# Hybrid trunk: stick-breaking attention, pooling, gated FFN and recurrent layers

A Trainium2 kernel in Tile, and a series of changes to it. Each change is traced through the code, then its result is given.

For its products with weights the kernel splits each fp32 operand into a high and a low float32r part, and `mm3` sums three products per block in PSUM. In the first phase `g_sample` walks pages of cached keys and values, and between its units it draws work from `fill`, a chain of generators for projections, pooling, prompt attention and the output projection. There the PE keeps the order in which the code issues its matmuls, while the other engines are scheduled as their inputs and slots become ready. Tiles share slots by tag: eight each for `xh` and `xl`, three for `whl`, nineteen for `q`, seven for `s`, and, in the first phase, two PSUM slots each for `d`, `z` and `t`. Later phases run FFN and recurrent layers, with `Residual` doing residual sums and normalisation.

## The inputs

The reference program's inputs, by name, type and shape:

~~~text
x_prompt: float32 [1, 512, 1024]
x_sample: float32 [8, 8, 1024]
cache_sb_k: float32 [1, 160, 128, 8, 64]
cache_sb_v: float32 [1, 160, 128, 8, 64]
page_table: int32 [8, 16]
state_pool: float32 [1, 8, 15, 512]
state_lru_conv: float32 [1, 8, 3, 1024]
state_lru_h: float32 [1, 8, 1024]
state_ffn_conv: float32 [2, 8, 2, 2816]
meta_tokens: float32 [16, 1024]
sb_w_in: float32 [1, 1024, 2048]
sb_logit_bias: float32 [1, 8]
sb_w_out: float32 [1, 1024, 1024]
pool_w: float32 [1, 4, 128, 128]
pool_scale: float32 [1, 512]
lru_w_in: float32 [1, 1024, 2048]
lru_conv_w: float32 [1, 4, 1024]
lru_conv_b: float32 [1, 1024]
lru_w_a: float32 [1, 8, 128, 128]
lru_b_a: float32 [1, 1024]
lru_w_x: float32 [1, 8, 128, 128]
lru_b_x: float32 [1, 1024]
lru_lambda: float32 [1, 1024]
lru_w_out: float32 [1, 1024, 1024]
ffn_w_up: float32 [2, 1024, 5632]
ffn_conv_w: float32 [2, 3, 2816]
ffn_conv_b: float32 [2, 2816]
ffn_w_down: float32 [2, 2816, 1024]
ln_g: float32 [2, 2, 1024]
ln_b: float32 [2, 2, 1024]
~~~

## The kernel

This version passes the check below. Parts that the changes do not touch are left out, as marked.

~~~python
from contextlib import ExitStack, nullcontext
from collections import deque
from functools import partial
from itertools import chain
import concourse.bass as bass
import concourse.tile as tile
from concourse import mybir
from concourse._compat import with_exitstack
F32 = mybir.dt.float32
F32R = mybir.dt.float32r
BF16 = mybir.dt.bfloat16
I32 = mybir.dt.int32
AF = mybir.ActivationFunctionType
OP = mybir.AluOpType
PSUM = bass.MemoryType.PSUM
D = 1024
KB = 8
NMETA, SEQ = 16, 512
TP = NMETA + SEQ
NS, TS = 8, 8
T = TP + NS * TS
HEADS, HD = 8, 64
PAGE, NPAGES = 128, 16
FFN = 2816
FB = FFN // 128
LGROUPS = ((0, 3), (3, 8))
GROUPS = ((0, 8), (8, 16), (16, 22))
CW = 296
CH = ((0, CW), (CW, T))
SKIP = 14
CH2 = ((SKIP, CW), (CW, T))
ALPHA = 4.0 ** 0.25
EPS = 1e-5
NEG = -1e30
ORDER = ('w0 r0 r1 r2 r3 p0 g0 p1 B01 g1 r4 p2 r5 p3 E01 B23 g2 g3 w1 p4 r6 p5 E23 B45 r7 g4 p6 g5 p7 E45 B67 g6 g7 E67 '
         'o0 o1 o2 o3 o4 o5 o6 o7')
NR = 2
HPS, HPN, HP = 400, 200, 10
KEPT = 3
LAG = 2
STEP = 3.5
HQ, EP = 19, 14
PRO = 6
JOINT = 4
WINDOWS = (2, 4, 8, 16)
CTX = 15
BW = 3 + TP + NS * 11
XW = TP + NS * (1 + TS)
CX = ((0, XW // 2), (XW // 2, XW))
_SM = {}
# ... lines 51 to 55 left out
NSM = _n
_CN = {}
# ... lines 58 to 61 left out
NCN = _n
@with_exitstack
def trunk(ctx: ExitStack, tc: tile.TileContext, I, O):
    nc = tc.nc
    pe, act, dve, pool, sp = nc.tensor, nc.scalar, nc.vector, nc.gpsimd, nc.sync
    con = ctx.enter_context(tc.tile_pool(name="con", bufs=1))
    wp = ctx.enter_context(tc.tile_pool(name="wp", bufs=3))
    xo = ctx.enter_context(tc.tile_pool(name="xo", bufs=8))
    hq = ctx.enter_context(tc.tile_pool(name="hq", bufs=HQ))
    lp = ctx.enter_context(tc.tile_pool(name="lp", bufs=1))
    sm = con.tile([128, NSM], F32, name="sm")
    ident = con.tile([128, 128], F32, name="ident")
    pti = con.tile([1, NS * NPAGES], I32, name="pti")
    nhb = con.tile([128, 10], F32, name="nhb")
    def smc(k, i):
        a = _SM[k][0] + i
        return sm[:, a:a + 1]
    def smr(k):
        return sm[:, _SM[k][0]:_SM[k][1]]
    zero = con.tile([128, 1], F32, name="zero")
    dve.memset(zero, 0.0)
    junk = con.tile([128, 1], F32, name="junk")
    ones = con.tile([128, 128], F32, name="ones")
    dve.memset(ones, 1.0 / D)
    def split(h, l, src, le=None):
        act.activation(h, src, AF.Copy)
        (le or dve).tensor_tensor(l, src, h.bitcast(F32), op=OP.subtract)
    wcfg = {"n": 0, "pools": [(wp, "whl")], "dma": sp}
    def weights(src, nk, le=None, parts=1, between=None):
        raw = wp.tile([128, 1024], F32, tag="wraw", name="wraw", bufs=2)
        wpool, tag = wcfg["pools"][wcfg["n"] % len(wcfg["pools"])]
        wcfg["n"] += 1
        w = wpool.tile([128, 2, 1024], F32R, tag=tag, name="whl")
        step = nk * 128 // parts
        for i in range(parts):
            if len(src.shape) == 3:
                wcfg["dma"].dma_start(raw[:, :nk * 128].rearrange("p (b n) -> p b n", b=src.shape[1]), src)
            else:
                wcfg["dma"].dma_start(raw[:, i * step:i * step + step], src[:, i * step:i * step + step])
        for i in range(parts):
            c = slice(i * step, i * step + step)
            split(w[:, 0, c], w[:, 1, c], raw[:, c], le)
            if between is not None:
                between(i)
        return w
    def mm3(ps, w, xh, xl, lo, hi, nk, k0=0, k1=None):
        n = 3 * k0
        k1 = nk if k1 is None else k1
        for wi, x in ((0, xh), (1, xh), (0, xl)):
            for k in range(k0, k1):
                s = slice(k * 128, (k + 1) * 128)
                pe.matmul(ps, lhsT=w[:, wi, s], rhs=x[k][:, lo:hi],
                          start=(n == 0), stop=(n == 3 * nk - 1))
                n += 1
    def blk(name, dt=F32):
        return hq.tile([128, T], dt, tag="q", name=name)
    def pairA(pfx, i, n=T):
        return (xo.tile([128, XW], F32R, tag="xh", name=f"{pfx}h{i}")[:, :n],
                xo.tile([128, XW], F32R, tag="xl", name=f"{pfx}l{i}")[:, :n])
    def tilesA(pfx):
        t = [pairA(pfx, i) for i in range(KB)]
        return [a for a, _ in t], [b for _, b in t]
    def tilesB(pfx):
        return ([blk(f"{pfx}h{i}", F32R) for i in range(KB)], [blk(f"{pfx}l{i}", F32R) for i in range(KB)])
    rr = {0: [lp.tile([128, CW], F32, name=f"r0_{m}") for m in range(KB)]}
    psum, lpool = {}, {0: lp}
    class Residual:
        def __init__(self, wsrc, nk, ih, il, gain, ln, last=False, chunks=CH, keep=3):
            self.__dict__.update(wsrc=wsrc, nk=nk, ih=ih, il=il, gain=gain, ln=ln, last=last, chunks=chunks, keep=keep)
            self.w = {}
            self.pend = deque()
            self.c, self.rest, self.first, self.s, self.dev = {}, {}, {}, {}, {}
            self.xh = self.xl = None
        def x(self, ci, m):
            lo, hi = self.chunks[ci]
            return rr[ci][m][:, lo - CH[ci][0]:hi - CH[ci][0]]
        def lt(self, ci, tag):
            lo, hi = self.chunks[ci]
            tag += str(ci)
            return lpool[ci].tile([128, CH[ci][1] - CH[ci][0]], F32, tag=tag, name=tag, bufs=2 if tag[:2] == "sq" else 1)[:, :hi - lo]
        def ps(self, ci, name):
            lo, hi = self.chunks[ci]
            return psum["l"](name)[:, :hi - lo]
# ... lines 145 to 189 left out
        def finish(self, ci, prev):
            self.pend.append(prev)
            self.pend.append(partial(self.stats, ci))
            for m in range(KB):
                self.pend.append(partial(self.urgent, HPN, self.norm, ci, m))
        def urgent(self, n, f, *args):
            with tc.high_priority(n):
                f(*args)
# ... lines 198 to 222 left out
        def stats(self, ci):
            S1, S2 = self.c[ci]
            del self.s[ci]
            mu, q2 = self.ps(ci, "mu"), self.ps(ci, "q2")
            rest = self.rest[ci]
            for p, S, k in ((mu, S1, 0), (q2, S2, 1)):
                for i, r in enumerate([S] + [x[k] for x in rest]):
                    pe.matmul(p, lhsT=ones, rhs=r, start=i == 0, stop=i == len(rest))
            self.c[ci] = mu, q2
            self.urgent(HPS, self.deviation, ci, S1, S2)
        def deviation(self, ci, S1, S2):
            mu, q2 = self.c[ci]
            act.activation(S1, mu, AF.Square)
            act.activation(junk, mu[:, :1], AF.Abs_reciprocal_sqrt, scale=0.0, bias=ones[:, :1])
            self.dev[ci] = dve.scalar_tensor_tensor(S2, q2, EPS, S1, op0=OP.add, op1=OP.subtract)
            act.activation(S1, S2, AF.Abs_reciprocal_sqrt)
            t = self.lt(ci, "sq")
            dve.scalar_tensor_tensor(t, S1, -0.5, S1, op0=OP.mult, op1=OP.mult)
            dve.tensor_tensor(t, t, S2, op=OP.mult)
            dve.scalar_tensor_tensor(q2, t, 1.5, S1, op0=OP.add, op1=OP.mult)
            if not self.last and self.xh is None:
                self.xh, self.xl = tilesB("x")
        def norm(self, ci, m):
# ... lines 246 to 249 left out
            with tc.issue_after(self.dev[ci].ins):
                dve.tensor_tensor(x, x, mu, op=OP.subtract)
            dve.scalar_tensor_tensor(x, x, g, rs, op0=OP.mult, op1=OP.mult)
            act.activation(x, x, AF.Identity, bias=b)
            if self.last:
                sp.dma_start(O["y"][:, m, lo - SKIP:hi - SKIP], x)
            else:
                h = self.xh[m][:, lo:hi]
                act.activation(h, x, AF.Copy)
                pool.tensor_tensor(self.xl[m][:, lo:hi], x, h.bitcast(F32), op=OP.subtract)
        def pop(self, n=1):
            for _ in range(n):
                if self.pend:
                    self.pend.popleft()()
        def second(self):
            for k, _ in enumerate(self.mms(1)):
                if k == 0:
                    self.pop()
                elif k >= 2:
                    self.pop(1 if k < 12 else 2)
    with ExitStack() as c1:
        kvp = c1.enter_context(tc.tile_pool(name="kvp", bufs=3))
        p1 = c1.enter_context(tc.tile_pool(name="p1", bufs=1))
        tp = c1.enter_context(tc.tile_pool(name="tp", bufs=7))
        ps = c1.enter_context(tc.tile_pool(name="ps1", bufs=1, space=PSUM))
        def pst(tag, name):
            return ps.tile([128, 512], F32, tag=tag, name=name, bufs={"d": 2, "z": 2, "t": 2}.get(tag, 1))
        psum["d"] = partial(pst, "d")
        psum["l"] = partial(pst, "z")
        def tmp(name, dt=F32, n=T):
            return hq.tile([128, n], dt, tag="q", name=name)
        def small(name):
            return tp.tile([128, 257], F32, tag="s", name=name)
        xh, xl = tilesA("x")
        def load_x():
            lo, hi = CH[0]
            for i in range(KB):
                sp.dma_start(rr[0][i], I["xT"][:, i, lo:hi])
                split(xh[i][:, lo:hi], xl[i][:, lo:hi], rr[0][i])
        raw = wp.tile([128, 1024], F32, tag="wraw", name="wraw", bufs=2)
        w0 = wp.tile([128, 2, 1024], F32R, tag="whl", name="whl")
        xr = []
        for i in range(KB):
            if i % 2 == 0:
                sp.dma_start(raw[:, i * 128:i * 128 + 256], I["w_qk"][0][:, i * 128:i * 128 + 256])
            xr.append(tmp(f"xr{i}", n=T - CW))
            sp.dma_start(xr[i], I["xT"][:, i, CH[1][0]:])
        for i in range(KB):
            if i % 2 == 0:
                c = slice(i * 128, i * 128 + 256)
                split(w0[:, 0, c], w0[:, 1, c], raw[:, c])
            split(xh[i][:, CH[1][0]:], xl[i][:, CH[1][0]:], xr[i])
        wqk = [w0, weights(I["w_qk"][1], KB)]
        load_x()
# ... lines 304 to 309 left out
        cn = p1.tile([128, 66], F32, name="cn")
        sp.dma_start(cn, I["const"][:, _CN["inv"][0]:])
        mk = tmp("mk")
        sp.dma_start(mk[:, :464], I["const"][:, 128:592])
        mb = p1.tile([128, 128 + 464], BF16, name="mb")
# ... lines 315 to 320 left out
        def qk(m, ch, w):
            lo, hi = CH[ch]
            p = pst("d", "pqk")[:, :hi - lo]
            for k in (0, 4):
                mm3(p, w, xh, xl, lo, hi, KB, k, k + 4)
                if k == 0:
                    yield 1.5, 0.73
            if m < 4:
                act.activation(qT[m][:, lo:hi], p, AF.Copy)
            else:
                act.activation(kT[m - 4][:, lo:hi], p, AF.Copy)
                if ch == 0:
                    sp.dma_start(O["kT"][:, m - 4, :], kT[m - 4])
            yield 1.5, 0.73
        order = [(0, 1)]
        for m in range(1, KB):
# ... lines 337 to 345 left out
        for b in range(2):
            t = p1.tile([128, 4, 4, 32], F32, name=f"qb{b}")
# ... lines 348 to 354 left out
        qt = p1.tile([128, 4, 32], F32, name="qt")
# ... lines 356 to 360 left out
        qz = [[p1.tile([128, 128], F32, name=f"qz{h2}_{i}") for i in range(2)] for h2 in range(2)]
# ... lines 362 to 364 left out
        ots = p1.tile([128, 4, 80], F32, name="ots")
        st = {}
        def weigh(z, n, bias, nbias, carry, new):
            sg = new("sg")
            kp = new("kp")
            act.activation(sg[:, :n], z[:, :n], AF.Sigmoid, bias=bias, scale=0.125)
            act.activation(kp[:, :n], z[:, :n], AF.Sigmoid, bias=nbias, scale=-0.125)
            dve.tensor_tensor_scan(kp[:, n - 1::-1], kp[:, n - 1::-1], zero.to_broadcast([128, n]),
                                   1.0 if carry is None else carry, op0=OP.mult, op1=OP.add)
            if carry is None:
                dve.tensor_tensor(sg[:, :n - 1], sg[:, :n - 1], kp[:, 1:n], op=OP.mult)
            else:
# ... lines 377 to 379 left out
        def g_v():
            v.extend(hq.tile([128, 512], F32, tag="q", name=f"v{i}") for i in range(5))
            for half in range(2):
                w = [weights(I["w_v"][2 * half + i], KB) for i in range(2)]
                for i in range(5):
                    n = 128 if i < 4 else T - SEQ
                    p = pst("d", "pv")[:n, :256]
                    j = 0
                    for k in range(KB):
                        s = slice((k % 4) * 256, (k % 4 + 1) * 256)
                        for x, wi in ((xh, 0), (xl, 0), (xh, 1)):
                            pe.matmul(p, lhsT=x[k][:, i * 128:i * 128 + n], rhs=w[k // 4][:, wi, s],
                                      start=(j == 0), stop=(j == 3 * KB - 1))
                            j += 1
                    act.activation(v[i][:n, half * 256:(half + 1) * 256], p, AF.Copy)
                    if half == 1:
                        sp.dma_start(O["v"][i * 128:i * 128 + n, :], v[i][:n, :])
                    yield 2.6, 0.6
            st["v"] = True
        def g_qk():
            for m in range(KB - KEPT, KB):
                yield from qk(m, 0, wqk[m])
        def g_pool():
            pout = p1.tile([128, 4, 1 + NS, CTX], F32, name="pout")
            sp.dma_start(pout[:, :, 1:, :], I["st_pool"])
            dd = {}
            for g in (3, 2, 1, 0):
                w = weights(I["w_u"][g], KB)
                if g == 0:
                    wpl = weights(I["w_pool"], 4)
                W = WINDOWS[g]
                ue = [tmp(f"ue{g}"), small(f"us{g}")]
                nP = CTX + TP
                nS = NS * (CTX + TS)
                pool.memset(ue[0][:, :CTX], 0.0)
                us = ue[1][:, :nS].rearrange("p (s n) -> p s n", s=NS)
                pool.tensor_copy(us[:, :, :CTX], pout[:, g, 1:, :])
                for lo, hi in CH:
                    p = pst("d", "pu")[:, :hi - lo]
                    mm3(p, w, xh, xl, lo, hi, KB, 0, 4)
                    yield 1.5, 0.73
                    mm3(p, w, xh, xl, lo, hi, KB, 4, 8)
                    e = min(hi, TP)
                    act.activation(ue[0][:, CTX + lo:CTX + e], p[:, :e - lo], AF.Copy)
                    if hi > TP:
                        act.activation(us[:, :, CTX:], p[:, TP - lo:].rearrange("p (s n) -> p s n", s=NS), AF.Copy)
                    yield 1.5, 0.73
                pool.tensor_copy(pout[:, g, 0, :], ue[0][:, nP - CTX:nP])
                pool.tensor_copy(pout[:, g, 1:, :], us[:, :, TS:])
                d = ue[0]
                for part, n in ((0, nP), (1, nS)):
                    s = ue[part]
                    step = 1
                    while step < W:
                        s2 = (small if part else tmp)(f"s{g}_{part}_{step}")
                        dve.tensor_tensor(s2[:, step * 2 - 1:n], s[:, step * 2 - 1:n], s[:, step - 1:n - step],
                                          op=OP.add)
                        s = s2
                        step *= 2
                    if part == 0:
                        m = small(f"pm{g}")
                        dve.tensor_tensor(m[:, :16], s[:, CTX:CTX + 16], cn[:, g * 16:g * 16 + 16], op=OP.mult)
                        dve.tensor_tensor(m[:, :16], m[:, :16], ue[0][:, CTX:CTX + 16], op=OP.subtract)
                        dve.scalar_tensor_tensor(d[:, CTX:n], s[:, CTX:n], 1.0 / W, ue[0][:, CTX:n],
                                                 op0=OP.mult, op1=OP.subtract)
                        dve.tensor_copy(d[:, CTX:CTX + 16], m[:, :16])
                    else:
                        sv = s[:, :n].rearrange("p (s n) -> p s n", s=NS)[:, :, CTX:]
                        ds = p1.tile([128, NS * TS], F32, name=f"ds{g}")
                        dve.scalar_tensor_tensor(ds.rearrange("p (s n) -> p s n", s=NS), sv, 1.0 / W,
                                                 us[:, :, CTX:], op0=OP.mult, op1=OP.subtract)
                dd[g] = d, ds
            sp.dma_start(O["pool"], pout)
            oh, ol = st["o"] = tilesA("o")
            def parts(g):
                d, ds = dd[g]
                dh, dl = tmp(f"dh{g}", F32R), tmp(f"dl{g}", F32R)
                split(dh[:, :TP], dl[:, :TP], d[:, CTX:CTX + TP])
                split(dh[:, TP:], dl[:, TP:], ds)
                return g, dh, dl
            nxt = parts(3)
            for g in (2, 1, 0, None):
                g0, dh, dl = nxt
                if g is not None:
                    nxt = parts(g)
                yield 0.0
                for lo, hi in CH:
                    p = pst("d", "pp")[:, :hi - lo]
                    j = 0
                    for wi, x in ((0, dh), (0, dl), (1, dh)):
                        pe.matmul(p, lhsT=wpl[:, wi, g0 * 128:g0 * 128 + 128], rhs=x[:, lo:hi],
                                  start=(j == 0), stop=(j == 2))
                        j += 1
                    sc = smc("psc", g0)
                    act.activation(oh[4 + g0][:, lo:hi], p, AF.Copy, scale=sc)
                    dve.scalar_tensor_tensor(ol[4 + g0][:, lo:hi], p, sc, oh[4 + g0][:, lo:hi].bitcast(F32),
                                             op0=OP.mult, op1=OP.subtract)
                yield 0.8
        def g_prompt():
            oh, ol = st["o"]
            acc, zq, aq = {}, deque(), deque()
            def zs(c, i, h2):
                h, n = 2 * c + h2, 128 * (i + 1)
                rows = slice(h2 * 64, h2 * 64 + 64)
                q = qz[h2][i % 2]
                pool.tensor_copy(q[rows, :], qT[c][rows, i * 128:n])
                z = pst("z", "zp")
                pe.matmul(z[:, :n], lhsT=q, rhs=kT[c][:, :n], start=True, stop=False)
                pe.matmul(z[:, i * 128:n], lhsT=idb, rhs=cmb, start=False, stop=True)
                return weigh(z, n, smc("hb", h), nhb[:, h:h + 1], None, tmp)[0]
            def tr(c, i, h2, a):
                n = 128 * (i + 1)
                t = pst("t", "tpp")
                for k in range(i + 1):
                    pe.transpose(t[:, k * 128:k * 128 + 128], a[:, k * 128:k * 128 + 128], ident)
                A = p1.tile([128, 512], F32, tag="at", name=f"at{c}_{i}_{h2}", bufs=4)
                act.activation(A[:, :n], t[:, :n], AF.Copy)
                return A
            def av(c, i, at):
                if i == 0:
                    acc[c] = pst("op", "op")
                o, n = acc[c], 128 * (i + 1)
                for k in range(i + 1):
                    for h2 in range(2):
                        h = 2 * c + h2
                        pe.matmul(o[h2 * 64:h2 * 64 + 64, i * 128:n], lhsT=v[k][:, h * 64:h * 64 + 64],
                                  rhs=at[h2][:, k * 128:k * 128 + 128], start=(k == 0), stop=(k == i))
                if i == 3:
                    split(oh[c][:, :SEQ], ol[c][:, :SEQ], o)
            steps = [(c, i, h2) for c in range(4) for i in range(4) for h2 in range(2)]
            for s in steps + [None] * (LAG + 3):
                if s is not None:
                    zq.append((s, zs(*s)))
                    yield 0.25 * (s[1] + 1)
                if len(zq) > LAG or (s is None and zq):
                    (c, i, h2), a = zq.popleft()
                    aq.append(((c, i), tr(c, i, h2, a)))
                    yield 0.12 * (i + 1)
                if len(aq) > 2 or (s is None and len(aq) > 1):
                    at = [aq.popleft(), aq.popleft()]
                    av(*at[0][0], [x[1] for x in at])
                    yield 0.3 * (at[0][0][1] + 1)
        def g_tail():
            z = pst("z", "zt")
            z2 = pst("z", "zt2")
            for c in range(4):
                pe.matmul(z[c * 32:c * 32 + 32, :], lhsT=qt[:, c, :], rhs=kT[c][:, :512], start=True, stop=True)
            for c in range(4):
                pe.matmul(z2[c * 32:c * 32 + 32, :16], lhsT=qt[:, c, :], rhs=kT[c][:, 512:TP],
                          start=True, stop=False)
            pe.matmul(z2[:, :16], lhsT=idb, rhs=tmb, start=False, stop=True)
            tb, tnb = smc("hbr", 1), nhb[:, 9:10]
            a2, carry = weigh(z2, 16, tb, tnb, None, small)
            a1, _ = weigh(z, 512, tb, tnb, carry, tmp)
            yield 0.6
            t = pst("t", "tt")
            for k in range(4):
                pe.transpose(t[:, k * 128:k * 128 + 128], a1[:, k * 128:k * 128 + 128], ident)
            an1 = tmp("an1")
            act.activation(an1[:, :512], t, AF.Copy)
            t = pst("t", "tt")
            pe.transpose(t[:16, :128], a2[:, :16], ident)
            an2 = small("an2")
            act.activation(an2[:16, :128], t[:16, :128], AF.Copy)
            yield 1.5, 0.73
            o = pst("op", "op")
            for k in range(5):
                for c in range(4):
                    l = an1[:, k * 128 + c * 32:k * 128 + c * 32 + 32] if k < 4 else an2[:16, c * 32:c * 32 + 32]
                    vv = v[k] if k < 4 else v[4][:16]
                    pe.matmul(o[c * 32:c * 32 + 32, :128], lhsT=l, rhs=vv[:, c * 128:c * 128 + 128],
                              start=(k == 0), stop=(k == 4))
            ot = small("ot")
            act.activation(ot[:, :128], o[:, :128], AF.Copy)
            t = pst("t", "tt")
            pe.transpose(t[:, :128], ot[:, :128], ident)
            tv = t[:, :128].rearrange("p (c h q) -> p c h q", c=4, h=2)
            for h2 in range(2):
                rows = slice(h2 * 64, h2 * 64 + 64)
                dve.tensor_copy(ots[rows, :, :16], tv[rows, :, h2, :])
            yield 2.0
        def g_out():
            st["res"] = Residual(I["w_o"], KB, *st["o"], ALPHA, 0, keep=2)
            yield from st["res"].mms(0)
        def g_sample():
            hp = partial(tc.high_priority, HP)
            sb, snb = smc("hbr", 0), nhb[:, 8:9]
            last = NPAGES // 2 - 1
            units = [(r, u) for r in range(4) for u in [None] + list(range(last, -1, -1))]
            paged = [x for x in units if x[1] is not None]
            carry, acc, kts, vts, an0 = {}, {}, {}, {}, {}
            page = {}
            def load(src, tiles, n):
# ... lines 573 to 575 left out
                t = tiles[r, u] = kvp.tile([128, 2, 2, 512], F32, tag=src, name=src)
                for b in range(2):
                    for j in range(2):
                        g = (2 * r + b) * NPAGES + 2 * u + j
                        if g not in page:
                            page[g] = nc.values_load(
                                pti[0:1, g:g + 1], engines=(mybir.EngineType.SP,), min_val=0,
                                max_val=I["ck"].shape[0] - 1,
                                skip_runtime_bounds_check_because="page ids index the pool")
                        pg = page[g] if src == "ck" else page.pop(g)
                        sp.dma_start(t[:, b, j, :], I[src][bass.ds(pg, 1)].rearrange("o p n -> (o p) n"))
            def logits(r, u):
                z = pst("z", "zs")
                if u is None:
                    for b in range(2):
                        for c in range(4):
                            pe.matmul(z[c * 32:c * 32 + 32, :80], lhsT=qb[b][:, c, r, :], rhs=kT[c][:, SEQ:T],
                                      start=(b == 0), stop=False)
                    pe.matmul(z[:, :80], lhsT=idb, rhs=smb[:, r * 80:r * 80 + 80], start=False, stop=True)
                    return z, 80
                kt = kts.pop((r, u))
                for b in range(2):
                    for c in range(4):
                        pe.matmul(z[c * 32:c * 32 + 32, :256].rearrange("p (j n) -> p j n", j=2),
                                  lhsT=qb[b][:, c, r, :], rhs=kt[:, b, :, c * 128:c * 128 + 128],
                                  start=(b == 0), stop=(b == 1))
                return z, 256
            def soften(r, z, n):
                a, carry[r] = weigh(z, n, sb, snb, carry.get(r), small)
                return a
            def transp(r, u, a):
                t = pst("t", "ts")
                an = small("an0" if u is None else "an")
                if u is None:
                    an0[r] = an
                    pe.transpose(t[:80, :128], a[:, :80], ident)
                    act.activation(an[:80, :128], t[:80, :128], AF.Copy)
                else:
                    for j in range(2):
                        pe.transpose(t[:, j * 128:j * 128 + 128], a[:, j * 128:j * 128 + 128], ident)
                    act.activation(an[:, :256], t[:, :256], AF.Copy)
                return an
            def weighted(r, u, an):
                if u == last:
                    acc[r] = pst("os", "av").rearrange("p (b n) -> p b n", b=2)[:, :, :128]
                av, vt = acc[r], vts.pop((r, u))
                for j in range(2):
                    for c in range(4):
                        pe.matmul(av[c * 32:c * 32 + 32], lhsT=an[:, j * 128 + c * 32:j * 128 + c * 32 + 32],
                                  rhs=vt[:, :, j, c * 128:c * 128 + 128],
                                  start=(u == last and j == 0), stop=False, skip_group_check=True)
                if u == 0:
                    for c in range(4):
                        for b in range(2):
                            pe.matmul(av[c * 32:c * 32 + 32, b, :], lhsT=an0[r][:80, c * 32:c * 32 + 32],
                                      rhs=v[4][:80, c * 128:c * 128 + 128], start=False, stop=(b == 1),
                                      skip_group_check=True)
# ... lines 633 to 637 left out
            def finish(r, os_):
                t = pst("t", "ts")
                pe.transpose(t[:, :128], os_[:, 128:256], ident)
                tv = t[:, :128].rearrange("p (c b h q) -> p c b h q", c=4, b=2, h=2)
                for h2 in range(2):
                    rows = slice(h2 * 64, h2 * 64 + 64)
                    dve.tensor_copy(ots[rows, :, 16 + r * 16:32 + r * 16].rearrange("p c (b q) -> p c b q", b=2),
                                    tv[rows, :, :, h2, :])
# ... lines 646 to 650 left out
            for k in range(-1, len(units) + 1):
                cur = units[k] if 0 <= k < len(units) else None
                nxt = units[k + 1] if k + 1 < len(units) else None
                prev = units[k - 1] if k >= 1 else None
                if prev is not None and prev[1] == 0:
                    while "v" not in st:
                        clk -= spend(next(fill))
                fin = None
                if nxt is not None:
                    if nxt[1] is not None:
                        load("ck", kts, nk)
                        load("cv", vts, nv)
                        nk, nv = nk + 1, nv + 1
                    with hp():
                        z = logits(*nxt)
                if prev is not None and prev[1] is not None:
                    with hp():
                        fin = weighted(*prev, an)
                with hp():
                    an_ = transp(*cur, a) if cur is not None else None
                    if nxt is not None:
                        a = soften(nxt[0], *z)
                    if done is not None:
                        finish(*done)
                an, done = an_, fin
                clk += STEP
                while clk > 0.0:
                    f = next(fill, None)
                    if f is None:
                        break
                    clk -= spend(f)
            finish(*done) if done is not None else None
        def spend(f):
            return f[0] if isinstance(f, tuple) else f
        fill = chain(g_qk(), g_v(), g_pool(), g_prompt(), g_tail(), g_out())
        with tc.manual_schedule(engines={mybir.EngineType.PE}):
            g_sample()
            for _ in fill:
                pass
        oh, ol = st["o"]
        for c in range(4):
            split(oh[c][:, SEQ:], ol[c][:, SEQ:], ots[:, c, :])
        res = st["res"]
    rp = ctx.enter_context(tc.tile_pool(name="rp", bufs=1))
    lpool[1] = rp
    ps = ctx.enter_context(tc.tile_pool(name="ps2", bufs=1, space=PSUM))
    w2 = ctx.enter_context(tc.tile_pool(name="w2", bufs=3))
    ep = ctx.enter_context(tc.tile_pool(name="ep", bufs=EP))
    wcfg.update(pools=[(wp, "whl"), (w2, "w2")], dma=sp)
    def pd(name, n=512):
        return ps.tile([128, 512], F32, tag="d", name=name, bufs=4)[:, :n]
    psum["d"] = pd
    psum["l"] = lambda name: ps.tile([128, 512], F32, tag="l", name=name, bufs=4)
    psum["hold"] = True
    def et(name, dt=F32, n=BW):
        return ep.tile([128, n], dt, tag="e", name=name)
    rr[1] = [rp.tile([128, T - CW], F32, name=f"r1_{m}") for m in range(KB)]
    for m in range(KB):
        sp.dma_start(rr[1][m], I["xT"][:, m, CH[1][0]:])
    def evac_ext(e, p, lo, hi, k):
        z = min(hi, TP)
        act.activation(e[:, k + lo:k + z], p[:, :z - lo], AF.Copy)
        if hi > TP:
            ev = e[:, k + TP:k + TP + NS * (k + TS)].rearrange("p (s n) -> p s n", s=NS)
            act.activation(ev[:, :, k:], p[:, TP - lo:].rearrange("p (s n) -> p s n", s=NS), AF.Copy)
    def ext_view(e, k):
        return e[:, k + TP:k + TP + NS * (k + TS)].rearrange("p (s n) -> p s n", s=NS)
    def ffn(L, res, last):
# ... lines 719 to 721 left out
        fst = rp.tile([128, FB, NS, 2], F32, tag="fst", name=f"fst{L}")
        sp.dma_start(fst, I["st_ffn"][L])
        fout = rp.tile([128, FB, 1 + NS, 2], F32, tag="fout", name=f"fout{L}")
        es, ts = {}, {}
        def g_chunk(j, w, ci):
            lo, hi = chunks[ci]
            p = pd("pg", hi - lo)
            mm3(p, w, xh, xl, lo, hi, KB, 0, 4)
            yield
            mm3(p, w, xh, xl, lo, hi, KB, 4, 8)
            if ci == 0:
                e = es[j] = et(f"ge{j}")
                pool.memset(e[:, :2 + skip], 0.0)
                pool.tensor_copy(ext_view(e, 2)[:, :, :2], fst[:, j])
            evac_ext(es[j], p, lo, hi, 2)
            yield
        def conv(j):
            e = es.pop(j)
            ev = ext_view(e, 2)
            pool.tensor_copy(fout[:, j, 0, :], e[:, TP:TP + 2])
# ... lines 742 to 745 left out
            t = ts[j] = et(f"gc{j}")
            dve.tensor_scalar(t[:, :n], e[:, :n], cws[0], smc("fcb", L * FB + j), op0=OP.mult, op1=OP.add)
            dve.scalar_tensor_tensor(t[:, :n], e[:, 1:n + 1], cws[1], t[:, :n], op0=OP.mult, op1=OP.add)
            dve.scalar_tensor_tensor(t[:, :n], e[:, 2:n + 2], cws[2], t[:, :n], op0=OP.mult, op1=OP.add)
            act.activation(t[:, :n], t[:, :n], AF.Gelu_apprx_tanh)
        def val(j):
            t = ts.pop(j)
            tv = t[:, 2 + TP:2 + TP + NS * (TS + 2)].rearrange("p (s n) -> p s n", s=NS)[:, :, :TS]
            wv = weights(I["w_vv"][L, j], KB)
# ... lines 755 to 763 left out
            h, l = pairA("f", j)
            split(h[:, skip:], l[:, skip:], f[:, skip:], pool)
            return h, l
        ws = {}
        n = 0
        for j in range(PRO):
            ws[j] = weights(I["w_g"][L, j], KB, pool)
            for _ in g_chunk(j, ws[j], 0):
                if n == 0:
                    res.pop()
                elif n >= 2:
                    res.pop(2)
                n += 1
        res.pop(99)
        for j in range(PRO):
            for _ in g_chunk(j, ws[j], 1):
                pass
            conv(j)
        for gi, (a, b) in enumerate(GROUPS):
# ... lines 783 to 793 left out
            if gi < len(GROUPS) - 1:
                for m in range(KB):
                    w = weights(I[f"w_d{gi}"][L, m], nk)
                    for ci, (lo, hi) in enumerate(chunks):
                        p = pd("pdn", hi - lo)
                        mm3(p, w, hh, hl, lo, hi, nk)
                        x = rr[ci][m][:, lo - CH[ci][0]:]
                        dve.scalar_tensor_tensor(x, x, ALPHA if gi == 0 else 1.0, p, op0=OP.mult, op1=OP.add)
            else:
# ... lines 803 to 808 left out
    lst = rp.tile([128, KB, NS, 3], F32, tag="fst", name="lst")
    sp.dma_start(lst, I["st_conv"])
    lco = rp.tile([128, KB, 1 + NS, 3], F32, name="lco")
    lho = rp.tile([128, KB, 1 + NS], F32, name="lho")
    lm = smr("lam")
    sc4 = con.tile([128, KB], F32, name="sc4")
    w1 = con.tile([128, 4, KB], F32, name="w1")
    dve.tensor_scalar(w1[:, 0], lm, -1.0, None, op0=OP.mult)
    dve.tensor_tensor(w1[:, 1], lm, w1[:, 0], op=OP.max)
    act.activation(w1[:, 1], w1[:, 1], AF.Sigmoid, scale=-1.0)
    dve.tensor_scalar(w1[:, 2], w1[:, 1], -1.0, 2.0, op0=OP.mult, op1=OP.add)
    dve.reciprocal(w1[:, 2], w1[:, 2])
# ... lines 821 to 830 left out
    sc8 = con.tile([128, KB], F32, name="sc8")
# ... lines 832 to 835 left out
    def rec_c(i, w, ci):
        lo, hi = CH[ci]
        p = pd("prc", hi - lo)
        mm3(p, w, xh, xl, lo, hi, KB, 0, 4)
        yield
        mm3(p, w, xh, xl, lo, hi, KB, 4, 8)
        if ci == 0:
            e = es[i] = et(f"re{i}")
            pool.memset(e[:, :3], 0.0)
            pool.tensor_copy(ext_view(e, 3)[:, :, :3], lst[:, i])
        evac_ext(es[i], p, lo, hi, 3)
        yield
    def gate_c(i, w, ci):
        lo, hi = CH[ci]
        p = pd("pgt", hi - lo)
        mm3(p, w, xh, xl, lo, hi, KB, 0, 4)
        yield
        mm3(p, w, xh, xl, lo, hi, KB, 4, 8)
        if ci == 0:
            gts[i] = blk(f"gt{i}")
        act.activation(gts[i][:, lo:hi], p, AF.Copy)
        yield
# ... lines 858 to 877 left out
    def starts(t):
        return t[:, TP:XW].rearrange("p (s n) -> p s n", s=NS)[:, :, 0:1]
    def tokens(t):
        return t[:, TP:XW].rearrange("p (s n) -> p s n", s=NS)[:, :, 1:]
    order = {}
    def after(key):
        return tc.issue_after(order[key].ins) if key in order else nullcontext()
# ... lines 885 to 925 left out
    def gelu(ids):
        with after("sig"):
            for i in ids:
                order["gelu"] = act.activation(gts[i], gts[i], AF.Gelu_apprx_tanh)
    def fin(i):
        hs, y = hss.pop(i), gts.pop(i)
        dve.tensor_tensor(y[:, :TP], y[:, :TP], hs[:, :TP], op=OP.mult)
        yv = y[:, TP:].rearrange("p (s n) -> p s n", s=NS)
        dve.tensor_tensor(yv, yv, tokens(hs), op=OP.mult)
        h, l = ys[i] = pairA("y", i)
        dve.tensor_copy(h, y)
        pool.tensor_tensor(l, y, h.bitcast(F32), op=OP.subtract)
# ... lines 938 to 995 left out
_OUTS = {"y": (128, KB, T - SKIP), "kT": (128, 4, T), "v": (T, 512), "pool": (128, 4, 1 + NS, CTX),
# ... lines 997 to 1000 left out
    def put(k, a):
        lo, hi = _CN[k]
        c[:, lo:hi] = a.reshape(128, hi - lo)
# ... lines 1004 to 1016 left out
def _pack(inp):
    import numpy as np
    A = {k: np.asarray(a) for k, a in inp.items()}
    ac = np.ascontiguousarray
    out = {}
    def feat(a):
        f = a.shape[-1] // 128
        return np.moveaxis(a.reshape(a.shape[:-1] + (f, 128)), -1, 0)
    def wblk(w):
        k, m = w.shape
        return ac(w.reshape(k // 128, 128, m // 128, 128).transpose(2, 1, 0, 3).reshape(m // 128, 128, k))
# ... lines 1028 to 1054 left out
    def put(k, a):
        lo, hi = _SM[k]
        sm[:, lo:hi] = a.reshape(128, hi - lo)
# ... lines 1058 to 1077 left out
    def tok(a):
        a = np.moveaxis(a, (1, 0), (-2, -1))
        return a.reshape(a.shape[:-2] + (-1,))
# ... lines 1081 to 1088 left out
def kernel(**inputs):
    import concourse.bacc as _bacc
    from concourse.bass_utils import run_bass_kernel_spmd as _run
    arrays = _pack(inputs)
    nc = _bacc.Bacc("TRN2", target_bir_lowering=False, num_devices=1)
    ins = {k: nc.dram_tensor("in_" + k, a.shape, mybir.dt.from_np(a.dtype), kind="ExternalInput").ap()
           for k, a in arrays.items()}
    outs = {k: nc.dram_tensor("out_" + k, s, F32, kind="ExternalOutput").ap() for k, s in _OUTS.items()}
    with tile.TileContext(nc, schedule_with_timeline_sim=True) as tc:
        trunk(tc, ins, outs)
    r = _run(nc, [{"in_" + k: a for k, a in arrays.items()}], core_ids=[0])
    return _unpack({k: r.results[0]["out_" + k] for k in _OUTS})
~~~

## The check

Each version is built for the chip and then run in the instruction-level simulator with its race detector on. The run must end, and the outputs must be finite and agree with the reference within bounds. A version can fail by a data race (a PSUM bank conflict among them), a semaphore race, a deadlock, NaN or inf, wrong values, a read of memory that it has not written, or a refusal by the build. The simulator fills memory that was never written with NaN and refuses most reads of bytes that still belong to an earlier tile. Tile gives a tile its slot at its first write; tiles of one tag take their slots in the order in which the code first writes them, while other ready work may be reordered; a deadlock over slots is found when the kernel is built.

## Change 1, to the kernel above

This one passes the check and is taken as given; a later change starts from it.

~~~diff
--- before.py
+++ after.py
@@ -452,7 +452,7 @@
             sp.dma_start(O["pool"], pout)
             oh, ol = st["o"] = tilesA("o")
             def parts(g):
-                d, ds = dd[g]
+                d, ds = dd.pop(g)
                 dh, dl = tmp(f"dh{g}", F32R), tmp(f"dl{g}", F32R)
                 split(dh[:, :TP], dl[:, :TP], d[:, CTX:CTX + TP])
                 split(dh[:, TP:], dl[:, TP:], ds)
~~~

## Change 2, on top of change 1

~~~diff
--- before.py
+++ after.py
@@ -403,9 +403,28 @@
             pout = p1.tile([128, 4, 1 + NS, CTX], F32, name="pout")
             sp.dma_start(pout[:, :, 1:, :], I["st_pool"])
             dd = {}
+            oh, ol = st["o"] = tilesA("o")
+            def mixed(g):
+                d, ds = dd.pop(g)
+                dh, dl = tmp(f"dh{g}", F32R), tmp(f"dl{g}", F32R)
+                split(dh[:, :TP], dl[:, :TP], d[:, CTX:CTX + TP])
+                split(dh[:, TP:], dl[:, TP:], ds)
+                yield 0.0
+                for lo, hi in CH:
+                    p = pst("d", "pp")[:, :hi - lo]
+                    j = 0
+                    for wi, x in ((0, dh), (1, dh), (0, dl)):
+                        pe.matmul(p, lhsT=wpl[:, wi, g * 128:g * 128 + 128], rhs=x[:, lo:hi],
+                                  start=(j == 0), stop=(j == 2))
+                        j += 1
+                    sc = smc("psc", g)
+                    act.activation(oh[4 + g][:, lo:hi], p, AF.Copy, scale=sc)
+                    dve.scalar_tensor_tensor(ol[4 + g][:, lo:hi], p, sc, oh[4 + g][:, lo:hi].bitcast(F32),
+                                             op0=OP.mult, op1=OP.subtract)
+                yield 0.8
             for g in (3, 2, 1, 0):
                 w = weights(I["w_u"][g], KB)
-                if g == 0:
+                if g == 2:
                     wpl = weights(I["w_pool"], 4)
                 W = WINDOWS[g]
                 ue = [tmp(f"ue{g}"), small(f"us{g}")]
@@ -449,32 +468,12 @@
                         dve.scalar_tensor_tensor(ds.rearrange("p (s n) -> p s n", s=NS), sv, 1.0 / W,
                                                  us[:, :, CTX:], op0=OP.mult, op1=OP.subtract)
                 dd[g] = d, ds
+                if g < 2:
+                    yield from mixed(g + 2)
             sp.dma_start(O["pool"], pout)
-            oh, ol = st["o"] = tilesA("o")
-            def parts(g):
-                d, ds = dd.pop(g)
-                dh, dl = tmp(f"dh{g}", F32R), tmp(f"dl{g}", F32R)
-                split(dh[:, :TP], dl[:, :TP], d[:, CTX:CTX + TP])
-                split(dh[:, TP:], dl[:, TP:], ds)
-                return g, dh, dl
-            nxt = parts(3)
-            for g in (2, 1, 0, None):
-                g0, dh, dl = nxt
-                if g is not None:
-                    nxt = parts(g)
-                yield 0.0
-                for lo, hi in CH:
-                    p = pst("d", "pp")[:, :hi - lo]
-                    j = 0
-                    for wi, x in ((0, dh), (0, dl), (1, dh)):
-                        pe.matmul(p, lhsT=wpl[:, wi, g0 * 128:g0 * 128 + 128], rhs=x[:, lo:hi],
-                                  start=(j == 0), stop=(j == 2))
-                        j += 1
-                    sc = smc("psc", g0)
-                    act.activation(oh[4 + g0][:, lo:hi], p, AF.Copy, scale=sc)
-                    dve.scalar_tensor_tensor(ol[4 + g0][:, lo:hi], p, sc, oh[4 + g0][:, lo:hi].bitcast(F32),
-                                             op0=OP.mult, op1=OP.subtract)
-                yield 0.8
+            yield from mixed(1)
+            st["mix"] = mixed(0)
+            next(st["mix"])
         def g_prompt():
             oh, ol = st["o"]
             acc, zq, aq = {}, deque(), deque()
@@ -511,6 +510,11 @@
                 if s is not None:
                     zq.append((s, zs(*s)))
                     yield 0.25 * (s[1] + 1)
+                if s == steps[1]:
+                    yield from st["mix"]
+                if s is None and "tail" not in st:
+                    st["tail"] = g_tail()
+                    yield next(st["tail"])
                 if len(zq) > LAG or (s is None and zq):
                     (c, i, h2), a = zq.popleft()
                     aq.append(((c, i), tr(c, i, h2, a)))
@@ -682,7 +686,7 @@
             finish(*done) if done is not None else None
         def spend(f):
             return f[0] if isinstance(f, tuple) else f
-        fill = chain(g_qk(), g_v(), g_pool(), g_prompt(), g_tail(), g_out())
+        fill = chain(g_qk(), g_v(), g_pool(), g_prompt(), (f for f in iter(lambda: next(st["tail"], None), None)), g_out())
         with tc.manual_schedule(engines={mybir.EngineType.PE}):
             g_sample()
             for _ in fill:
~~~

Pool mixing moves into `mixed`, run between the `w_u` groups with group 0 finishing inside `g_prompt`; `wpl` loads earlier, and `g_tail` starts inside `g_prompt`. Two things are to be checked: whether `oh[7]` and `ol[7]` can get `xo` slots when `mixed(3)` writes them ahead of the last `w_u` products, and whether `wpl` keeps its `whl` slot until `mixed(0)` has read it.

`if g < 2:` issues `mixed(3)` at g = 1, ahead of the `w_u[0]` products. Tags `xh` and `xl` have eight slots each, filled by the x tiles, and at g = 0 `mm3` still reads all eight pairs for both chunks. `mixed(3)` puts one `pp` per chunk into tag `d`, which takes both of its slots. Each `pp` is first read by `act.activation(oh[4 + g][:, lo:hi], p, AF.Copy, scale=sc)`, for the first chunk the first write of `oh[7]`, with 0 of 8 `xh` slots free.

The next tile of tag `d` is `pu` for `w_u[0]`. It waits for a `pp`, the `pp` waits for `oh[7]`, `oh[7]` waits for an x tile, and the x tiles wait for the matmuls into that `pu`. The circle is closed. `ol[7]` lacks an `xl` slot in the same way, but its instruction reads `oh[7]` and so is met second.

For `whl`, `w_u[1]` and `w_u[0]` reuse the slots of `w_u[3]` and `w_u[2]`, and `wpl` keeps the third until its last reader. That place holds, yet `mixed(0)` never gets its turn: the build deadlocks.

Verdict: it deadlocks.

Result: the version deadlocked.

~~~text
DeadlockException: Deadlock detected!
Tile pu_2078 (needed by I-2079, InstMatmult from kernel.py::113) is waiting for a slot of tag 'd' of pool 'ps1' (bufs=2); all of that tag's slots are held by pp_2057, pp_2063.
Tile oh7_1482 (needed by I-2061, InstActivation from kernel.py::421) is waiting for a slot of tag 'xh' of pool 'xo' (bufs=8); all of that tag's slots are held by xh0_99, xh1_101, xh2_103, xh3_105, xh4_107, xh5_109, xh6_111, xh7_113.
Tile wraw_3842 (needed by I-3844, InstDMACopy from kernel.py::100) is waiting for a slot of tag 'wraw' (without tag= or offset=, a tile's tag is its name) of pool 'wp' (bufs=2); all of that tag's slots are held by wraw_3665, wraw_3755.
[cut]
~~~

## Change 3, to the kernel above

~~~diff
--- before.py
+++ after.py
@@ -457,24 +457,26 @@
                 split(dh[:, :TP], dl[:, :TP], d[:, CTX:CTX + TP])
                 split(dh[:, TP:], dl[:, TP:], ds)
                 return g, dh, dl
-            nxt = parts(3)
-            for g in (2, 1, 0, None):
-                g0, dh, dl = nxt
-                if g is not None:
-                    nxt = parts(g)
-                yield 0.0
+            def mixed(g, dh, dl):
                 for lo, hi in CH:
                     p = pst("d", "pp")[:, :hi - lo]
                     j = 0
-                    for wi, x in ((0, dh), (0, dl), (1, dh)):
-                        pe.matmul(p, lhsT=wpl[:, wi, g0 * 128:g0 * 128 + 128], rhs=x[:, lo:hi],
+                    for wi, x in ((0, dh), (1, dh), (0, dl)):
+                        pe.matmul(p, lhsT=wpl[:, wi, g * 128:g * 128 + 128], rhs=x[:, lo:hi],
                                   start=(j == 0), stop=(j == 2))
                         j += 1
-                    sc = smc("psc", g0)
-                    act.activation(oh[4 + g0][:, lo:hi], p, AF.Copy, scale=sc)
-                    dve.scalar_tensor_tensor(ol[4 + g0][:, lo:hi], p, sc, oh[4 + g0][:, lo:hi].bitcast(F32),
+                    sc = smc("psc", g)
+                    act.activation(oh[4 + g][:, lo:hi], p, AF.Copy, scale=sc)
+                    dve.scalar_tensor_tensor(ol[4 + g][:, lo:hi], p, sc, oh[4 + g][:, lo:hi].bitcast(F32),
                                              op0=OP.mult, op1=OP.subtract)
                 yield 0.8
+            nxt = parts(3)
+            for g in (2, 1, 0):
+                mix, nxt = mixed(*nxt), parts(g)
+                if g:
+                    yield from mix
+            st["mix"] = deque([mix, mixed(*nxt)])
+            del mix, nxt
         def g_prompt():
             oh, ol = st["o"]
             acc, zq, aq = {}, deque(), deque()
@@ -511,6 +513,11 @@
                 if s is not None:
                     zq.append((s, zs(*s)))
                     yield 0.25 * (s[1] + 1)
+                if s is not None and st["mix"]:
+                    yield from st["mix"].popleft()
+                if s is None and "tail" not in st:
+                    st["tail"] = g_tail()
+                    yield next(st["tail"])
                 if len(zq) > LAG or (s is None and zq):
                     (c, i, h2), a = zq.popleft()
                     aq.append(((c, i), tr(c, i, h2, a)))
@@ -682,7 +689,7 @@
             finish(*done) if done is not None else None
         def spend(f):
             return f[0] if isinstance(f, tuple) else f
-        fill = chain(g_qk(), g_v(), g_pool(), g_prompt(), g_tail(), g_out())
+        fill = chain(g_qk(), g_v(), g_pool(), g_prompt(), (f for f in iter(lambda: next(st["tail"], None), None)), g_out())
         with tc.manual_schedule(engines={mybir.EngineType.PE}):
             g_sample()
             for _ in fill:
~~~

The mixing matmuls move into a generator `mixed`, whose last two instances run inside `g_prompt`, and the first part of `g_tail` is issued before `g_prompt` drains. Two things are to be checked: whether the `hq` slots suffice while the deferred instances need their `dh` and `dl`, and whether the seven `tp` slots suffice while `g_tail` is paused with `a2` pending.

At `parts(3)` tag `q` carries the four `ue` tiles, read as `d`, plus `dh3` and `dl3`: six slots beside tiles standing since before `g_pool`, a demand the kernel above also makes. In `g_prompt`, `dh` and `dl` of groups 1 and 0 hold four, and the first `zs` adds `sg` and `kp`: six. `mixed(1)` is issued before the second `zs` and gives back two, which that `zs` takes: six again. `mixed(0)` then frees the last pair. Its three products are those summed before, in another order. The six slots that `parts(3)` already needed cover each of these points, so the `hq` slots suffice.

When `g_tail` starts, `tp` holds `an0[r]`, `os_`, and the next unit's `sg` and carrying `kp`: four. The 16-column `weigh` adds two: six of seven. The 512-column `weigh` uses `tmp` and takes `carry` before `yield 0.6`, so only `a2` stays. A sample unit during the pause needs `an0[r]`, the old carry, a new `an`, `sg` and `kp`: six with `a2`. Counting `os_` against `tp` as well makes seven. The chained iterator then resumes the tail, and `a2` is transposed and released.

Verdict: it passes the check.

Result: the version passed the check.

## Change 4, on top of change 3

~~~diff
--- before.py
+++ after.py
@@ -452,7 +452,7 @@
             sp.dma_start(O["pool"], pout)
             oh, ol = st["o"] = tilesA("o")
             def parts(g):
-                d, ds = dd[g]
+                d, ds = dd.pop(g)
                 dh, dl = tmp(f"dh{g}", F32R), tmp(f"dl{g}", F32R)
                 split(dh[:, :TP], dl[:, :TP], d[:, CTX:CTX + TP])
                 split(dh[:, TP:], dl[:, TP:], ds)
@@ -689,7 +689,7 @@
             finish(*done) if done is not None else None
         def spend(f):
             return f[0] if isinstance(f, tuple) else f
-        fill = chain(g_qk(), g_v(), g_pool(), g_prompt(), (f for f in iter(lambda: next(st["tail"], None), None)), g_out())
+        fill = chain(g_qk(), g_v(), g_pool(), g_prompt(), g_tail(), g_out())
         with tc.manual_schedule(engines={mybir.EngineType.PE}):
             g_sample()
             for _ in fill:
~~~

`parts` pops each pair from `dd`, and `fill` again chains a fresh `g_tail()` while `g_prompt` still starts its own instance in `st["tail"]` and advances it once. Two things are to be checked: whether the tiles written by the unfinished `g_tail` give back their slots and leave `ots` right, and whether `parts` pops each key of `dd` only once.

At the first `None` of `g_prompt`, `yield next(st["tail"])` runs one `g_tail` up to `yield 0.6`: matmuls into `z` and `z2`, then two `weigh` calls. `fill` now names a fresh `g_tail()`, and the guard `"tail" not in st` keeps `g_prompt` from making another. A slot returns after the last traced access of its tile; a suspended generator adds none. The two `z` slots therefore return after the Sigmoids, and the `small` and `tmp` pairs after the last instruction of `weigh` on them.

The fresh instance writes its own `z`, `z2`, `a2`, `carry` and `a1` from `kT`, `qt`, `idb` and `tmb`, which neither instance writes. `ots[rows, :, :16]` is written in the last block alone, which the first instance does not reach, so these columns of `ots` are written by the fresh instance alone, with the right values.

The `w_u` loop stores keys 3, 2, 1, 0 into `dd`. `parts(3)` and `parts(g)` for g in (2, 1, 0) pop each once, and `mixed` takes `g, dh, dl` from the returned tuple. Popping ends no slot: both `split` calls are accesses of `d` and `ds`.

Verdict: it passes the check.

Result: the version passed the check.

## Change 5, on top of change 3

~~~diff
--- before.py
+++ after.py
@@ -403,9 +403,29 @@
             pout = p1.tile([128, 4, 1 + NS, CTX], F32, name="pout")
             sp.dma_start(pout[:, :, 1:, :], I["st_pool"])
             dd = {}
+            oh, ol = st["o"] = tilesA("o")
+            def mixed(g):
+                d, ds = dd.pop(g)
+                dh, dl = tmp(f"dh{g}", F32R), tmp(f"dl{g}", F32R)
+                split(dh[:, :TP], dl[:, :TP], d[:, CTX:CTX + TP])
+                split(dh[:, TP:], dl[:, TP:], ds)
+                del d, ds
+                yield 0.0
+                for lo, hi in CH:
+                    p = pst("d", "pp")[:, :hi - lo]
+                    j = 0
+                    for wi, x in ((0, dh), (1, dh), (0, dl)):
+                        pe.matmul(p, lhsT=wpl[:, wi, g * 128:g * 128 + 128], rhs=x[:, lo:hi],
+                                  start=(j == 0), stop=(j == 2))
+                        j += 1
+                    sc = smc("psc", g)
+                    act.activation(oh[4 + g][:, lo:hi], p, AF.Copy, scale=sc)
+                    dve.scalar_tensor_tensor(ol[4 + g][:, lo:hi], p, sc, oh[4 + g][:, lo:hi].bitcast(F32),
+                                             op0=OP.mult, op1=OP.subtract)
+                yield 0.8
             for g in (3, 2, 1, 0):
                 w = weights(I["w_u"][g], KB)
-                if g == 0:
+                if g == 2:
                     wpl = weights(I["w_pool"], 4)
                 W = WINDOWS[g]
                 ue = [tmp(f"ue{g}"), small(f"us{g}")]
@@ -449,34 +469,13 @@
                         dve.scalar_tensor_tensor(ds.rearrange("p (s n) -> p s n", s=NS), sv, 1.0 / W,
                                                  us[:, :, CTX:], op0=OP.mult, op1=OP.subtract)
                 dd[g] = d, ds
+                del d, ds, s, s2, ue, us, sv, m
+                if g < 2:
+                    yield from mixed(g + 2)
             sp.dma_start(O["pool"], pout)
-            oh, ol = st["o"] = tilesA("o")
-            def parts(g):
-                d, ds = dd[g]
-                dh, dl = tmp(f"dh{g}", F32R), tmp(f"dl{g}", F32R)
-                split(dh[:, :TP], dl[:, :TP], d[:, CTX:CTX + TP])
-                split(dh[:, TP:], dl[:, TP:], ds)
-                return g, dh, dl
-            def mixed(g, dh, dl):
-                for lo, hi in CH:
-                    p = pst("d", "pp")[:, :hi - lo]
-                    j = 0
-                    for wi, x in ((0, dh), (1, dh), (0, dl)):
-                        pe.matmul(p, lhsT=wpl[:, wi, g * 128:g * 128 + 128], rhs=x[:, lo:hi],
-                                  start=(j == 0), stop=(j == 2))
-                        j += 1
-                    sc = smc("psc", g)
-                    act.activation(oh[4 + g][:, lo:hi], p, AF.Copy, scale=sc)
-                    dve.scalar_tensor_tensor(ol[4 + g][:, lo:hi], p, sc, oh[4 + g][:, lo:hi].bitcast(F32),
-                                             op0=OP.mult, op1=OP.subtract)
-                yield 0.8
-            nxt = parts(3)
-            for g in (2, 1, 0):
-                mix, nxt = mixed(*nxt), parts(g)
-                if g:
-                    yield from mix
-            st["mix"] = deque([mix, mixed(*nxt)])
-            del mix, nxt
+            yield from mixed(1)
+            st["mix"] = mixed(0)
+            next(st["mix"])
         def g_prompt():
             oh, ol = st["o"]
             acc, zq, aq = {}, deque(), deque()
@@ -513,8 +512,8 @@
                 if s is not None:
                     zq.append((s, zs(*s)))
                     yield 0.25 * (s[1] + 1)
-                if s is not None and st["mix"]:
-                    yield from st["mix"].popleft()
+                if s == steps[1]:
+                    yield from st.pop("mix")
                 if s is None and "tail" not in st:
                     st["tail"] = g_tail()
                     yield next(st["tail"])
~~~

`mixed` now does splits and matmuls together, runs between the `w_u` groups, and pauses group 0 until `steps[1]`; `wpl` loads earlier and loop locals are deleted. Two things are to be checked: whether the `dh` and `dl` of the paused `mixed(0)` stay valid until it resumes, and whether `xo` has slots for `oh[7]` and `ol[7]` when `mixed(3)` precedes the last `w_u` products.

`next(st["mix"])` runs `mixed(0)` to `yield 0.0`, with `dh0` and `dl0` written by the two `split` calls. Their readers are the matmuls issued at `steps[1]`, after two `zs` calls have drawn `sg` and `kp` from the same tag `q`. A slot returns only after every access of its tile, and those matmuls are accesses, so no `sg` or `kp` can take these bytes. The `del` lines drop Python names and issue nothing. This place holds.

At g = 1 `yield from mixed(g + 2)` issues `mixed(3)` before the `w_u[0]` products. Its two `pp` tiles, one per chunk, fill both slots of tag `d`. The ACT copy that drains them makes the first write of `oh[7]`, in tag `xh`, whose eight slots hold `xh[0]` to `xh[7]`. Both chunks of `w_u[0]` still have to read all eight, and the same holds for `ol[7]` in `xl`, whose writer comes after the copy. Those products need a `pu` from tag `d`. So `pu` waits for `pp`, `pp` for `oh[7]`, `oh[7]` for an x tile, and the x tile for `pu`: a deadlock at build.

Verdict: it deadlocks.

Result: the version deadlocked.

~~~text
DeadlockException: Deadlock detected!
Tile pu_2078 (needed by I-2079, InstMatmult from kernel.py::113) is waiting for a slot of tag 'd' of pool 'ps1' (bufs=2); all of that tag's slots are held by pp_2057, pp_2063.
Tile oh7_1482 (needed by I-2061, InstActivation from kernel.py::422) is waiting for a slot of tag 'xh' of pool 'xo' (bufs=8); all of that tag's slots are held by xh0_99, xh1_101, xh2_103, xh3_105, xh4_107, xh5_109, xh6_111, xh7_113.
Tile wraw_3842 (needed by I-3844, InstDMACopy from kernel.py::100) is waiting for a slot of tag 'wraw' (without tag= or offset=, a tile's tag is its name) of pool 'wp' (bufs=2); all of that tag's slots are held by wraw_3665, wraw_3755.
[cut]
~~~
